# A change to a kernel

A Trainium2 kernel in Tile. Each change is traced through the code before it is run; then its result is given, and at the end why.

## The inputs

From the reference program:

~~~python
D_MODEL = 1024
BATCH = 1
SEQ = 256
DEPTH = 2
CTX_LEN = 256
GRID_W = 64
HEAD_DIM = 64
N_HEADS = 8
N_KV_HEADS = 2
GQA = N_HEADS // N_KV_HEADS
ATTN_WIDTH = N_HEADS * HEAD_DIM
KV_WIDTH = N_KV_HEADS * HEAD_DIM
WINDOW = 128
ATTN_BLOCK = 128
ATTN_SCALE = HEAD_DIM ** -0.5
ROPE_BASE = 10000.0
CONV_WIDTH = D_MODEL // 4
GM_WIDTH = D_MODEL // 4
GM_GROUPS = 4
GM_HEAD = GM_WIDTH // GM_GROUPS
CHUNK = 128
MIX_WIDTH = ATTN_WIDTH + CONV_WIDTH + GM_WIDTH
IN_WIDTH = ATTN_WIDTH + 2 * KV_WIDTH + 3 * CONV_WIDTH + 2 * GM_WIDTH
SPLIT_POINTS = (ATTN_WIDTH,
                ATTN_WIDTH + KV_WIDTH,
                ATTN_WIDTH + 2 * KV_WIDTH,
                ATTN_WIDTH + 2 * KV_WIDTH + CONV_WIDTH,
                ATTN_WIDTH + 2 * KV_WIDTH + 2 * CONV_WIDTH,
                ATTN_WIDTH + 2 * KV_WIDTH + 3 * CONV_WIDTH,
                ATTN_WIDTH + 2 * KV_WIDTH + 3 * CONV_WIDTH + GM_WIDTH)
N_GROUPS = 4
EXP_PER_GROUP = 8
TOP_K = 2
MOE_BLOCK = 128
def setup_inputs(seed=0):
    out = dict(first_inputs(seed))
    for name, value in second_inputs(seed + 1).items():
        if name != "x":
            out[name + "_2"] = value
    return out
def setup_inputs(seed=0):
    import zlib
    import numpy as np
    out = dict(_drawn_inputs(seed))
    spreads = {}
    factors = {'attn_sink': 8.0,
     'gm_bs': 5.396,
     'b_rg': 6.98,
     'b_re': 3.906,
     'swa_sinks_2': 8.0,
     'ssm_norm_w_2': 3.565,
     'norm_xq_w_2': 8.0,
     'norm_mem_w_2': 8.0}
    for name, (base, spread) in spreads.items():
        noise = np.random.default_rng([zlib.crc32(name.encode()), seed]).standard_normal(out[name].shape)
        drawn = base * np.exp(spread * noise) if base else spread * noise
        out[name] = __import__('jax').numpy.asarray(drawn.astype(out[name].dtype))
    for name, factor in factors.items():
        out[name] = (out[name] * factor).astype(out[name].dtype)
    return out
~~~

## The kernel

This version passes the check below. Parts that the changes do not touch are left out, as marked.

~~~python
# ... lines 1 to 6 stand in the diff
from concourse import mybir
from concourse.bass import ds
import concourse._compat as _compat
def _warn_once_fixed(msg, *args, **kwargs):
    pass
_compat.warn_once_per_call_stack = _warn_once_fixed
# ... lines 13 to 15 left out
BF = mybir.dt.bfloat16
# ... lines 17 to 20 left out
PSUM = bass.MemoryType.PSUM
DRAM = bass.MemoryType.DRAM
P = 128
D = 1024
KD = 8
S = 256
# ... lines 27 to 30 left out
NE = 32
# ... lines 32 to 36 left out
def make_plan(caps, order):
    lists = {"b": [], "m": [], "s": []}
    p = 0
    while p < len(caps):
# ... lines 41 to 44 left out
        else:
            n = P // c
            assert caps[p:p + n] == [c] * n
            lists["m" if c == 64 else "s"].append((c, list(range(p, p + n)), 0))
            p += n
    groups, blocks, stages = [], [], []
    for i, pat in enumerate(order):
        ids = list(range(len(groups), len(groups) + len(pat)))
        groups += [lists[ch].pop(0) for ch in pat]
        blocks.append(ids)
# ... lines 55 to 61 left out
def constants():
# ... lines 63 to 97 left out
    row, colp = (t // 64).astype(f), (t % 64).astype(f)
    ang = np.zeros((P, S), f)
    for d in range(P):
        pos = row if d % 64 < 32 else colp
# ... lines 102 to 111 left out
class Stream:
# ... lines 113 to 144 left out
    def push_kn(self, src, ks, n, level=0, queue=None):
        per = self.UNIT // n
        for k0 in range(0, ks, per):
            kk = min(per, ks - k0)
            def fn(t, k0=k0, kk=kk):
                with queue or ExitStack():
                    i = (self.nc.gpsimd if queue else self.nc.sync).dma_start(
                        t[:, :kk * n].rearrange("p (k f) -> p k f", k=kk),
                        src[k0 * P:(k0 + kk) * P].rearrange("(k p) f -> p k f", p=P)).ins
# ... lines 154 to 156 left out
    def push_ex(self, src, reg, k0, per, n):
        def fn(t):
            r = reg()
            self.last = self.nc.sync.dma_start(
                t[:, :per * n].rearrange("p (k f) -> p k f", k=per),
                src[ds(r, 1), k0 * P:(k0 + per) * P, :].rearrange("o (k p) f -> p (o k) f", p=P)).ins
        self.push(fn, 2)
    def get_kn(self, ks, n):
        per = self.UNIT // n
        units, views = [], []
        for k0 in range(0, ks, per):
            u = self.get()
            units.append(u)
            for k in range(min(per, ks - k0)):
                views.append(u[0][:, k * n:(k + 1) * n])
        return views, units
class Pair:
    def __init__(self, hi, lo):
        self.hi, self.lo = hi, lo
    def __getitem__(self, ix):
        return Pair(self.hi[ix], self.lo[ix])
class Kern:
# ... lines 179 to 189 left out
    def ev(self, out, in_, scale=None, bias=None, eng=None):
        nc = self.nc
        n = in_.free_size()
        if eng is None:
            eng = "act" if self.ld["act"] <= self.ld["dve"] else "dve"
        self.ld[eng] += n + 150
        if eng == "act":
            if scale is None and bias is None:
                nc.scalar.copy(out, in_)
            else:
                nc.scalar.activation(out, in_, AF.Identity, scale=1.0 if scale is None else scale,
                                     bias=0.0 if bias is None else bias)
        else:
            if scale is None and bias is None:
                nc.vector.tensor_copy(out, in_)
            elif bias is None:
                nc.vector.tensor_scalar(out, in_, scale, None, op0=OP.mult)
            else:
                nc.vector.tensor_scalar(out, in_, scale, bias, op0=OP.mult, op1=OP.add)
    def pt(self, tag="mm", shape=None, dt=F32):
        return self.ps.tile(shape or [P, 512], dt, name=self.nm("ps" + tag), tag=tag,
                            bufs={"mm": 4, "t": 2, "s": 2}[tag])
    def mm(self, out, lhsT, rhs, start, stop):
        return self.nc.tensor.matmul(out, lhsT, rhs, start=start, stop=stop).ins
# ... lines 214 to 220 stand in the diff
        if hi_eng == "act":
            self.nc.scalar.copy(out.hi, src)
        else:
            self.nc.vector.tensor_copy(out.hi, src)
        e = self.nc.vector if eng == "dve" else self.nc.gpsimd
        e.tensor_tensor(out.lo, src, out.hi.bitcast(F32), op=OP.subtract)
# ... lines 227 to 229 left out
    def get_split(self, n=256):
        ws = self.ws
        u = ws.get()
        if self.wsp:
            p = self.pair(self.wsp, [P, ws.UNIT], "wsplit", bufs=2)
        else:
            p = Pair(*(self.wb.tile([P, ws.UNIT], F32R, name=self.nm("wsplit"), tag=f"ws1_{self.wbi + z}", bufs=1)
                       for z in range(2)))
            self.wbi = 2 - self.wbi
        self.split(p, u[0], eng="dve")
        ws.done([u])
        return [p[:, k * n:(k + 1) * n] for k in range(ws.UNIT // n)]
# ... lines 242 to 244 left out
    def setup(self, es):
        nc, tc = self.nc, self.tc
        a = self.a
        cp = es.enter_context(tc.tile_pool(name="const", bufs=1))
# ... lines 249 to 270 left out
        self.identb = cp.tile([P, P], BF, name="identb")
        nc.vector.tensor_copy(self.identb, self.ident)
        self.mask = cp.tile([P, 3, P], BF, name="maskb")
# ... lines 274 to 287 left out
        ps = self.pt("s")
# ... lines 289 to 292 left out
    def ln_stats(self, pool, x):
# ... lines 294 to 297 left out
        mv = pool.tile([P, 2], F32, name=self.nm("bnmv"), tag="bnmv", bufs=4)
# ... lines 299 to 314 left out
        ps = self.pt("s")
# ... lines 316 to 318 left out
    def push_cols(self, w, c0, c1, level=0):
        for c in range(c0, c1, 256):
            self.ws.push_kn(w[:, c:c + 256], KD, 256, level)
# ... lines 322 to 331 left out
    def ada_chunk(self, l, n, pool):
        nc = self.nc
        ps = self.pt("mm")
# ... lines 335 to 340 left out
        self.ev(part, ps)
# ... lines 342 to 347 left out
    def bcast(self, pool, outs, cols):
        nc = self.nc
        n = len(outs)
        ps = self.pt("s")
        self.tr(ps[:8 * n, :P], cols)
# ... lines 353 to 356 left out
        for i, o in enumerate(outs):
            self.bc_last = nc.gpsimd.dma_start(o, row_b(d[8 * i:8 * i + 8, :], D)).ins
    def transposed_mod(self, pool, out, xs, A, B, c):
        nc = self.nc
        for k in range(0, KD, 2):
# ... lines 362 to 366 left out
            for kk in range(2):
                self.ev(x[:, kk, :], ps[:, kk * S:(kk + 1) * S], scale=A[:, k + kk, c:c + 1],
                        bias=B[:, k + kk, c:c + 1], eng="dve" if kk else "act")
            self.split(out[:, k:k + 2, c * S:(c + 1) * S], x)
    def raw_T(self, raw, xs, c):
        for k in range(0, KD, 2):
# ... lines 373 to 376 left out
            self.ev(raw[:, k:k + 2, c * S:(c + 1) * S], ps.rearrange("p (k t) -> p k t", k=2))
    def apply_mod(self, out, raw, A, B, k):
        for c in range(2):
            x = raw[:, k, c * S:(c + 1) * S]
            self.ev(x, x, scale=A[:, k, c:c + 1], bias=B[:, k, c:c + 1], eng="dve" if c else "act")
            self.split(out[:, k, c * S:(c + 1) * S], x, eng="pool" if k % 2 and not c else "dve")
    def fm(self, w, j, hT, n0, n1):
        ps = self.pt("mm")
        for k in range(KD):
            self.mm3(ps[:, :n1 - n0], w[k][:, j * P:(j + 1) * P], hT[:, k, n0:n1], k == 0, k == KD - 1)
        return ps[:, :n1 - n0]
# ... lines 388 to 394 stand in the diff
        t = pool.tile([P, S], F32, name=self.nm("ropet"), tag="ropet", bufs=2)
        nc.scalar.copy(t, ps)
        pr = self.pt("t")
        self.mm(pr[:, :S], R, t, True, True)
# ... lines 399 to 403 left out
    def softmax_pair(self, pool, sps, nk, scale, sink, P_out):
        nc = self.nc
        nh = len(sps)
        sm = lambda s: pool.tile([P, nh], F32, name=self.nm(s), tag=s, bufs=3)
        mx = sm("mx")
        for i, s in enumerate(sps):
            nc.vector.reduce_max(mx[:, i:i + 1], s[:, :nk], axis=AX.X)
        nm = sm("nm")
        if sink is not None:
            m = sm("m")
            nc.vector.scalar_tensor_tensor(m, mx, scale, sink, op0=OP.mult, op1=OP.max)
# ... lines 415 to 418 left out
        elif isinstance(scale, tuple):
            nc.vector.tensor_tensor(nm, mx, scale[1], op=OP.mult)
        else:
            nc.vector.tensor_scalar(nm, mx, -scale, None, op0=OP.mult)
        den = sm("den")
        for i, s in enumerate(sps):
            sc = scale[0][:, i:i + 1] if isinstance(scale, tuple) else scale
            nc.scalar.activation(P_out[i], s[:, :nk], AF.Exp, scale=sc, bias=nm[:, i:i + 1],
                                 accum_out=den[:, i:i + 1])
        rd = sm("rd")
        if sink is not None:
            nc.vector.tensor_tensor(den, den, es, op=OP.add)
# ... lines 431 to 437 stand in the diff
        k0 = keys[0] * P
        po = self.pt("s")
        pov = po.rearrange("p (c q) -> p c q", c=4)
        for kv in range(2):
            PT = pool.tile([P, nk, 2, 2, P], F32, name=self.nm("PT"), tag="PT", bufs=1)
            for cc in range(2):
                c = 2 * kv + cc
                sps = []
                for par in range(2):
                    b = 64 * par
# ... lines 448 to 457 stand in the diff
                for g0 in range(0, nk, 2):
                    g1 = min(nk, g0 + 2)
                    tp = self.pt("t")
                    for i in range(g0, g1):
                        for par in range(2):
                            o = ((i - g0) * 2 + par) * P
                            self.tr(tp[:, o:o + P], Pt[:, par, i * P:(i + 1) * P])
                    self.ev(PT[:, g0:g1, :, cc, :],
                            tp[:, :(g1 - g0) * 2 * P].rearrange("p (i r q) -> p i r q", r=2, q=P))
            for i, kt in enumerate(keys):
                for par in range(2):
                    b = 64 * par
                    self.mm(pov[b:b + 64, 2 * kv:2 * kv + 2, :], v[:, kt, 64 * kv:64 * kv + 64],
                            PT[:, i, par, :, :], i == 0, i == nk - 1)
        if gate is None:
            self.ev(out, pov)
        else:
            o = pool.tile([P, 4, P], F32, name=self.nm("ogate"), tag="ogate", bufs=1)
            nc.vector.tensor_tensor(o, pov, gate, op=OP.mult)
            self.split(out, o, eng="pool")
    def block1_layer(self, l, acc, hT, fill, after):
# ... lines 479 to 481 left out
        N = NT * P
        es = ExitStack()
        e2 = ExitStack()
        mp = e2.enter_context(tc.tile_pool(name=f"mix{l}", bufs=1))
        mixT = mp.tile([P, KD, N], F32, name=f"mixT{l}")
# ... lines 487 to 495 left out
        self.dense_in(l, last, NT, hT, fill, mixT)
# ... lines 497 to 502 left out
        if last:
            self.km = self.s2_es.enter_context(self.rpool("km"))
            mT = self.km.tile([P, KD, S], F32, name="memT", tag="K1", bufs=1)
# ... lines 506 to 513 left out
        tok = self.pair(es.enter_context(self.rpool(f"tokp{l}")), [P, NT, D], f"tok{l}")
        G2 = lp.tile([P, 1 if last else 2, D], F32, name=f"G2_{l}")
# ... lines 516 to 530 left out
    def dense_in(self, l, last, NT, hT, fill, mixT):
        nc, tc, a = self.nc, self.tc, self.a
        N = NT * P
        pq = nc.scalar if last else nc.sync
        with ExitStack() as es:
            dp = es.enter_context(self.rpool(f"din{l}"))
            c1 = dp.tile([P, 896], F32, name=f"c1_{l}")
# ... lines 538 to 546 left out
            get_split = lambda: pre.pop(0) if pre else self.get_split()
            sinkB = dp.tile([P, 8], F32, name=f"sinkB{l}")
            pq.dma_start(sinkB, row_b(a["attn_sink"][l], 8))
            with self.rpool(f"att{l}") as ap_:
                qT = dp.tile([P, 4, N], F32, name=f"qT{l}")
                kT = dp.tile([P, 512], F32, name=f"kT{l}")
# ... lines 553 to 636 left out
                for t in range(NT):
                    bs = dp.tile([P, 6], F32, name=self.nm("gbs"), tag="gbs", bufs=2)
                    nc.vector.bn_stats(bs, gv[:, t, :])
                    mv = dp.tile([P, 2], F32, name=self.nm("gmv"), tag="gmv", bufs=2)
# ... lines 641 to 672 left out
    def dense_out(self, l, last, NT, acc, mixT, wr, br, lgc, lbc, logits, tok, G2, mid):
# ... lines 674 to 677 left out
        with tc.tile_pool(name=f"dout{l}", bufs=1) as dp:
# ... lines 679 to 685 left out
            cols = dp.tile([P, 3, nw, KD], F32, name=f"rowc{l}")
# ... lines 687 to 763 left out
    def dense_out_tail(self, l, t, dp, acc, st, A, B, lin, lg, lb, pl, logits, tok, end):
        nc = self.nc
        z = acc[t]
        mv = dp.tile([P, 2], F32, name=self.nm("bnmv"), tag="bnmv", bufs=4)
# ... lines 768 to 774 left out
        nc.scalar.activation(z, z, AF.Identity, scale=rs, bias=nb)
# ... lines 776 to 784 left out
    def route(self, pool, lg, NT, M, gate):
# ... lines 786 to 810 left out
        m1, _, oh1 = first_max(el, self.w8, 8)
# ... lines 812 to 819 left out
        def gates():
# ... lines 821 to 839 left out
    def plan(self, pool, rp, NT, M, gate):
        nc = self.nc
        N = NT * P
# ... lines 843 to 885 left out
        pos = pool.tile([P, NT, NE], F32, name=self.nm("pos"))
# ... lines 887 to 940 left out
    def moe(self, l, NT, lp, tok, logits, acc, G2):
        nc, tc, a = self.nc, self.tc, self.a
        groups, blocks, stages = self.plans[NT]
        with (self.rpool if NT == 2 else lambda n: tc.tile_pool(name=n, bufs=1))(f"rt{l}") as rp:
            M = rp.tile([P, NT, NE], F32, name=f"M{l}")
            gate = rp.tile([P, NT, NE], F32, name=f"gate{l}")
            for ll, n in self.ADA_RT[l]:
                self.ada_chunk(ll, n, rp)
            gates = self.route(rp, logits, NT, M, gate)
# ... lines 950 to 961 left out
        if l:
            self.k0 = self.km.tile([P, KD, S], F32, name="mkT0", tag="K0", bufs=1)
# ... lines 964 to 981 left out
    def moe_main(self, l, NT, pl, tok, acc, G2):
        nc, tc = self.nc, self.tc
        N = NT * P
        groups, blocks, stages = self.plans[NT]
        who = (0, 0, 1, 1)[:NT]
        with tc.tile_pool(name=f"moeb{l}", bufs=1) as mp, tc.tile_pool(name=f"moe{l}", bufs=1) as mp0:
            T = lambda shape, tag, bufs, dt=F32: (mp0 if tag in ("xT", "G", "gcol") else mp).tile(
                shape, dt, name=self.nm(tag), tag=tag, bufs=bufs)
            def prep(b):
# ... lines 991 to 1014 left out
                def gates():
# ... lines 1016 to 1067 left out
            for si, (b, z, g) in enumerate(stages):
# ... lines 1069 to 1113 left out
                if not any(zz == "B" and bb == b for bb, zz, _ in stages[si:]) and b + 1 < len(blocks):
                    if not any(zz == "C" and bb == b and not any(z3 == "B" and b3 == b for b3, z3, _ in stages[x:])
                               for x, (bb, zz, _) in enumerate(stages[:si])):
                        nxt = prep(b + 1)
# ... lines 1118 to 1143 left out
    def fallback(self, l, NT, pl, tok, acc, G2, T):
# ... lines 1145 to 1147 left out
        with tc.If(fv > 0):
# ... lines 1149 to 1152 left out
            nc.vector.tensor_tensor(ov, pl["pos"], self.cap[NT][:, None, :].to_broadcast([P, NT, NE]), op=OP.is_ge)
# ... lines 1154 to 1164 left out
            with tc.For_i(0, NE, 1) as e:
# ... lines 1166 to 1169 left out
                def product(src, k, c, lhs, ps, first, last):
                    w = T([P, 512], "hT", 2)
                    nc.sync.dma_start(w, a[src][l][ds(e, 1), k * P:(k + 1) * P, c].rearrange("o p f -> p (o f)"))
                    for t in range(NT):
                        tp = self.pt("t")
                        self.tr(tp[:, 0:P], lhs(t))
                        xT = T([P, 512], "yh0", 1)[:, 0:P]
# ... lines 1177 to 1204 left out
    def ln_z(self, pool, r):
        rs, nb = self.ln_stats(pool, r)
        self.nc.scalar.activation(r, r, AF.Identity, scale=rs, bias=nb)
    def ln2(self, l, acc):
        nc, tc, a = self.nc, self.tc, self.a
        with tc.tile_pool(name=f"ln2_{l}", bufs=1) as dp:
            lg = dp.tile([P, D], F32, name=f"lng2_{l}")
            nc.scalar.dma_start(lg, row_b(a["ln2_g"][l], D))
            lb = dp.tile([P, D], F32, name=f"lnb2_{l}")
            nc.scalar.dma_start(lb, row_b(a["ln2_b"][l], D))
# ... lines 1215 to 1222 left out
    def rms_recip(self, pool, ss):
# ... lines 1224 to 1229 left out
        nc.scalar.activation(sd, ss, AF.Sqrt, bias=self.epsc, scale=1.0 / D)
# ... lines 1231 to 1233 left out
    def norm_T(self, hT, xs, ssq, wcol):
        nc = self.nc
        with self.rpool(self.nm("ntmp")) as tp:
            dg = []
            for t in range(2):
# ... lines 1239 to 1241 left out
                dg.append(d)
            for k in range(0, KD, 2):
                self.scaled_T(hT, xs, wcol, k, lambda o, i, t: self.mm(o, i, dg[t], True, True))
    def scaled_T(self, hT, xs, wcol, k, tr):
        nc = self.nc
        ps = self.pt("t")
# ... lines 1248 to 1250 left out
        for kk in range(2):
            o, p_ = hT[:, k + kk, :], ps[:, kk * S:(kk + 1) * S]
            w = wcol[:, k + kk:k + kk + 1]
            if not isinstance(o, Pair):
                nc.scalar.activation(o, p_, AF.Copy, scale=w)
                continue
            nc.scalar.activation(o.hi, p_, AF.Copy, scale=w)
            nc.vector.scalar_tensor_tensor(o.lo, p_, w, o.hi.bitcast(F32), op0=OP.mult, op1=OP.subtract)
    def push_block2(self, l):
        a = self.a
        w = a["w_in_2"][l]
        cols = lambda n, l: self.push_cols(a[n][l], 0, D)
        if l == 0:
            cols("w_mv_2", 0)
        self.push_cols(w, 0, 2816)
# ... lines 1266 to 1277 stand in the diff
            xp = pool or es.enter_context(self.rpool(f"memx{l}"))
            xs, ssq = [], []
            if pool:
                m = self.km.tile([P, 2, D], F32, name="memx0", tag="K0", bufs=1)
                nc.scalar.dma_start(m, a["mem_2"][0].rearrange("(t p) d -> p t d", p=P))
                xs = [m[:, t, :] for t in range(2)]
            else:
                with self.tc.issue_after(self.ws.last):
                    for t in range(2):
                        x = xp.tile([P, D], F32, name=self.nm("memx"))
                        nc.sync.dma_start(x, a["mem_2"][0, t * P:(t + 1) * P, :])
                        xs.append(x)
            for x in xs:
# ... lines 1291 to 1293 left out
                ssq.append(q)
            self.norm_T(mT, xs, ssq, self.prm[l]["nmw"] if wcol is None else wcol)
    def mem_k0(self, mT, mkT, us):
        for u in us:
            w, units = self.k0w[u]
            with self.tc.issue_after(self.pe_marks[u]) if u in [0, 1] else ExitStack():
                for j in range(2):
# ... lines 1301 to 1303 left out
                    self.ev(mkT[:, 2 * u + j, :], ps[:, :S], eng="act")
            self.ws.done(units)
    def mem_v0(self, mT, mv):
        for u in range(4):
            w, units = self.ws.get_kn(KD, 256)
            for t in range(2):
                ps = self.pt("mm")
                for k in range(KD):
# ... lines 1312 to 1324 stand in the diff
    def log1p_exp_neg_abs(self, pool, x, shape):
        nc = self.nc
        T = lambda n: pool.tile(shape, F32, name=self.nm(n), tag=n, bufs=1)
        e, w, ln, mk = T("lpe"), T("lpw"), T("lpl"), T("lpm")
        nc.vector.scalar_tensor_tensor(e, x, -1.0, x, op0=OP.mult, op1=OP.max)
        nc.scalar.activation(e, e, AF.Exp, scale=-1.0)
# ... lines 1331 to 1340 left out
    def params2_load(self, sp):
        nc, a = self.nc, self.a
        self.small = deque()
        load = lambda o, i: self.small.append(lambda: nc.sync.dma_start(o, i))
        self.c2 = sp.tile([P, 896], F32, name="c2")
        load(self.c2, a["cst_2"])
        self.prm = []
        for l in range(2):
            r = {}
            rows = r["rows"] = sp.tile([P, P], F32, name=f"rows{l}", tag=f"rows{l}", bufs=1)
# ... lines 1351 to 1359 left out
            def rowb(n, k):
                t = sp.tile([P, k], F32, name=self.nm(n))
                load(t, row_b(a[n][l], k))
                return t
            r["sinkB"] = rowb("swa_sinks_2", 8)
            dtb = r["dtb"] = sp.tile([P, 24], F32, name=f"dtb{l}")
# ... lines 1366 to 1368 left out
            dsk = r["dsk"] = sp.tile([P, 8], F32, name=f"dsk{l}")
            for par in range(2):
                src = a["d_skip_2"][l]
                load(dsk[64 * par:64 * par + 64, :],
                     bass.AP(tensor=src.tensor, offset=src.offset + par, ap=[[0, 64], [2, 8]]))
            self.prm.append(r)
    def params2(self, sp):
        nc, a = self.nc, self.a
        c2 = self.c2
        trif = sp.tile([P, S], F32, name="trif")
        nc.vector.tensor_copy(trif, self.tri[:, 0:S])
        sel3 = sp.tile([P, 24], BF, name="sel3")
        nc.vector.tensor_scalar(sel3, self.iota[:, 0:24], self.rcol[:, 2:3], None, op0=OP.is_equal)
        rsc = sp.tile([P, 1], F32, name="rsc")
        nc.vector.tensor_scalar(rsc, self.rcol[:, 2:3], 7.5, -9.0, op0=OP.is_lt, op1=OP.mult)
        nc.vector.tensor_scalar(rsc, rsc, 1.0, None, op0=OP.add)
        for l, r in enumerate(self.prm):
# ... lines 1386 to 1390 left out
            cols = sp.tile([P, n], F32, name=f"prm{l}")
# ... lines 1392 to 1405 left out
    def gates2(self, l, hT, dp):
        nc, r = self.nc, self.prm[l]
        fd = dp.tile([P, 2, 24], F32, name=f"fd{l}")
        ps = self.pt("s")
# ... lines 1410 to 1412 left out
        self.ev(fdT, ps[0:32, 0:S])
        ps = self.pt("s")
# ... lines 1415 to 1430 left out
        ps = self.pt("s")
# ... lines 1432 to 1436 left out
        dst = dp.tile([P, 16], F32, name=f"dst{l}")
        nc.vector.tensor_tensor(dst, ps[:, 32:48], nacs[:, 0, :], op=OP.add)
        nc.scalar.activation(dst, dst, AF.Exp)
        ps = self.pt("s")
        row = lambda i: L[:, i].rearrange("p r c -> p (r c)")
# ... lines 1442 to 1446 left out
        c3 = dp.tile([96, S], BF, name=f"c3{l}")
        nc.vector.tensor_copy(c3, x)
        part = dp.tile([96, S], BF, name=f"c3p{l}")
        nc.vector.tensor_tensor(x, x, c3, op=OP.subtract)
        nc.vector.tensor_copy(part, x)
        nc.gpsimd.tensor_copy(c3[32:64], part[32:64])
        nc.vector.tensor_tensor(x, x, part, op=OP.subtract)
        nc.gpsimd.tensor_copy(c3[64:96], x[64:96])
        return dt, nacs, dst, c3
    def row_of(self, l, h, n=P):
        return self.prm[l]["sel3"][0:96, h:h + 1].to_broadcast([96, n])
    def block2_layer(self, l, xs, ssq, start):
        nc, tc = self.nc, self.tc
        r = self.prm[l]
        with ExitStack() as es:
            ma = es.enter_context(self.rpool(f"b2m{l}"))
            mixA = self.pair(ma, [P, 8, S], f"mixA{l}")
            with ExitStack() as e2:
                dp = e2.enter_context(self.rpool(f"b2d{l}"))
                eh, e3 = ExitStack(), ExitStack()
                hT = self.pair(eh.enter_context(self.rpool(f"b2h{l}")), [P, KD, S], "h2T")
                self.norm_T(hT, xs, [q[:, 0:1] for q in ssq] if start else ssq, r["wmix"])
                if start:
                    start()
                gates = self.gates2(l, hT, dp)
# ... lines 1472 to 1482 stand in the diff
                e3.close()
                em = ExitStack()
                mp = em.enter_context(tc.tile_pool(name=f"ma{l}", bufs=1))
                hT = self.pair(mp, [P, KD, S], "hqT")
                dp = e2.enter_context(self.rpool(f"b2o{l}"))
                for u in range(4):
                    w = self.get_split()
                    for t in range(2):
                        ps = self.tm(w, self.mixB, t, 0, 256)
# ... lines 1492 to 1497 left out
    def swa_proj(self, l, hT, dp):
        nc, r = self.nc, self.prm[l]
        R, C, Sn = r["R"], r["C"], r["Sn"]
        qT = dp.tile([P, 4, S], F32, name=f"sqT{l}")
        kd = dp.tile([P, 2, S], F32, name=f"skd{l}")
        v = dp.tile([P, 2, P], F32, name=f"sv{l}")
        sg = dp.tile([P, 4, S], F32, name=f"sg{l}")
        for u in range(2):
            w = self.get_split()
            for j in range(2):
                self.rope(dp, qT[:, 2 * u + j, :], self.fm(w, j, hT, 0, S), R, C, Sn)
        kT = dp.tile([P, S], F32, name=f"skT{l}")
        w = self.get_split()
        self.rope(dp, kT, self.fm(w, 0, hT, 0, S), R, C, Sn)
        for q in range(2):
            ps = self.pt("t")
            self.mm(ps[:, :S], r["dup"][q], kT, True, True)
            self.ev(kd[:, q, :], ps[:, :S])
        vT = dp.tile([P, S], F32, name=f"svT{l}")
        self.ev(vT, self.fm(w, 1, hT, 0, S))
        ps = self.pt("t")
        for t in range(2):
            self.tr(ps[:, t * P:(t + 1) * P], vT[:, t * P:(t + 1) * P])
        self.ev(v.rearrange("p t f -> p (t f)"), ps[:, :S])
        for u in range(2):
            w = self.get_split()
# ... lines 1524 to 1556 stand in the diff
        for qb in range(2):
            nk = qb + 1
            po = self.pt("s")
            pov = po.rearrange("p (c q) -> p c q", c=4)
            for c in range(4):
# ... lines 1562 to 1573 stand in the diff
                for i in range(nk):
                    for par in range(2):
                        self.tr(tp[:, (i * 2 + par) * P:(i * 2 + par + 1) * P], Pt[:, par, i * P:(i + 1) * P])
                PT = dp.tile([P, nk, 2, P], F32, name=self.nm("fPT"), tag="fPT", bufs=2)
                self.ev(PT.rearrange("p i r q -> p (i r q)"), tp[:, :nk * 2 * P])
                for i in range(nk):
                    for par in range(2):
                        self.mm(pov[64 * par:64 * par + 64, c, :], v[:, i, (2 * c + par) * 64:(2 * c + par + 1) * 64],
                                PT[:, i, par, :], i == 0, i == nk - 1)
            o = dp.tile([P, 4, P], F32, name=self.nm("fo"), tag="fo", bufs=1)
            nc.vector.tensor_tensor(o, pov, sg[:, :, qb * P:(qb + 1) * P], op=OP.mult)
            self.split(mixT[:, 4:8, qb * P:(qb + 1) * P], o, eng="pool")
    def ssm_proj(self, l, hT, dp):
# ... lines 1587 to 1598 stand in the diff
                ps = self.fm(w, j, hT, 0, S)
                x = dp.tile([P, S + 3], F32, name=self.nm("cvu"), tag="cvu", bufs=2)
                nc.gpsimd.memset(x[:, 0:3], 0.0)
                nc.scalar.copy(x[:, 3:S + 3], ps)
                y = dp.tile([P, S], F32, name=self.nm("cvy"), tag="cvy", bufs=2)
                nc.scalar.activation(y, ps, AF.Identity, scale=cw[:, 36 + i:37 + i], bias=cbias[:, i:i + 1])
                for tap in range(3):
# ... lines 1606 to 1612 stand in the diff
        dsk, wssm = r["dsk"], r["wssm"]
        mixB = self.mixB = self.pair(es.enter_context(self.rpool(f"mixB{l}")), [P, 8, S], f"mixB{l}")
        dp = e3.enter_context(self.rpool(f"ssc{l}"))
        xd = dp.tile([P, 2, D], F32, name=f"xd{l}")
        for t in range(2):
            for h in range(2):
                ps = self.pt("t")
                for k in range(4):
                    self.tr(ps[:, k * P:(k + 1) * P], xT[:, 4 * h + k, t * P:(t + 1) * P])
# ... lines 1622 to 1625 left out
        ps = self.pt("t")
        for g in range(2):
            self.tr(ps[:, g * P:(g + 1) * P], xT[:, 8 + g, 0:P])
        bt = dp.tile([P, 2, P], F32, name=f"bt{l}")
        self.ev(bt.rearrange("p g n -> p (g n)"), ps[:, :2 * P])
        xd2 = []
        for g in range(2):
            x = dp.tile([P, 8, 64], F32, name=self.nm("xd2"), tag="dM", bufs=3)
            nc.gpsimd.tensor_tensor(x, xd[:, 0, g * 512:(g + 1) * 512].rearrange("p (h d) -> p h d", h=8),
                                    dst[:, 8 * g:8 * g + 8][:, :, None].to_broadcast([P, 8, 64]), op=OP.mult)
            xd2.append(x)
        cbT = dp.tile([P, 2, 2, P], F32, name=f"cbT{l}")
        ps = self.pt("t")
        for t in range(2):
            for g in range(2):
                o = (2 * t + g) * P
                self.mm(ps[:, o:o + P], xT[:, 8 + g, t * P:(t + 1) * P], xT[:, 10 + g, t * P:(t + 1) * P], True, True)
        self.ev(cbT.rearrange("p t g l -> p (t g l)"), ps)
        stt = dp.tile([P, 2, 512], F32, name=f"state{l}")
        for g in range(2):
            ps = self.pt("mm")
            self.mm(ps, bt[:, g, :], xd2[g].rearrange("p h d -> p (h d)"), True, True)
            self.ev(stt[:, g, :], ps)
        pss = self.pt("s")
        def decay(c):
            g = c // 4
            pd = self.pt("mm")
            for par in range(2):
                o = par * S
                self.mm(pd[:, o:o + S], self.row_of(l, 8 + 2 * c + par), c3, True, False)
                for t in range(2):
                    self.mm(pd[:, o + t * P:o + (t + 1) * P], self.identb, self.mask[:, 1, :], False, t == 1)
            M = dp.tile([P, 2, 2, P], F32, name=self.nm("dM"), tag="dM", bufs=3)
            for par in range(2):
                for t in range(2):
                    h = 2 * c + par
                    nc.scalar.activation(M[:, par, t, :], pd[:, (2 * par + t) * P:(2 * par + t + 1) * P], AF.Exp,
# ... lines 1663 to 1665 left out
        nxt = decay(0)
        for c in range(8):
            g = c // 4
            M, nxt = nxt, decay(c + 1) if c < 7 else None
            if c % 2 == 0:
                w = self.get_split()
            py = self.pt("mm")
            for t in range(2):
                for par in range(2):
                    h = 2 * c + par
                    self.mm(py[64 * par:64 * par + 64, t * P:(t + 1) * P], xd[:, t, h * 64:(h + 1) * 64],
                            M[:, par, t, :], True, True)
            pe = self.pt("t")
            for par in range(2):
                self.mm(pe[64 * par:64 * par + 64, 0:P], self.row_of(l, 8 + 2 * c + par, 64), c3[:, P:S], True, True)
            self.mm(pe[:, P:2 * P], stt[:, g, (c % 4) * P:(c % 4 + 1) * P], xT[:, 10 + g, P:S], True, True)
# ... lines 1682 to 1685 left out
            nc.vector.scalar_tensor_tensor(y, xT[:, c, :], dsk[:, c:c + 1], py[:, 0:S], op0=OP.mult, op1=OP.add)
            nc.vector.tensor_tensor(y[:, P:S], y[:, P:S], E, op=OP.add)
            o = zg[:, c, :]
            nc.gpsimd.tensor_tensor(o, o, y, op=OP.mult)
            m = mixB[:, c, :]
            nc.scalar.activation(m.hi, o, AF.Copy, scale=wssm[:, c:c + 1])
            nc.vector.scalar_tensor_tensor(m.lo, o, wssm[:, c:c + 1], m.hi.bitcast(F32), op0=OP.mult, op1=OP.subtract)
# ... lines 1693 to 1697 left out
            ps = self.tm(w, mixA, t, 0, 256)
            o = xs[t][:, u * 256:(u + 1) * 256]
            nc.vector.tensor_tensor(o, o, ps, op=OP.add)
        for t in range(2):
            nc.vector.reduce_sum(rb[:, t:t + 1], pss[:, 8 * t:8 * t + 8], axis=AX.X)
        nc.scalar.activation(rb, rb, AF.Sqrt, scale=1.0 / 1024, bias=self.epsc)
        nc.vector.reciprocal(rb, rb)
    def mem_attention(self, l, xs, ssq, dp, hT):
# ... lines 1706 to 1718 stand in the diff
            nc.vector.tensor_scalar(sc[1], sc[0], -1.0, None, op0=OP.mult)
            qT = dp.tile([P, KD, S], F32, name=f"mqT{l}")
            for u in range(4):
                w = self.get_split()
# ... lines 1723 to 1735 stand in the diff
                for m in range(2):
                    for qb in range(2):
                        self.tr(tp[:, m * S + qb * P:m * S + (qb + 1) * P], Pt[:, qb, m * P:(m + 1) * P])
                PT = dp.tile([P, 2, S], F32, name=self.nm("mPT"), tag="mPT", bufs=2)
                self.ev(PT.rearrange("p m q -> p (m q)"), tp)
                po = self.pt("s")
                for d in range(2):
                    for m in range(2):
                        self.mm(po[:, d * S:(d + 1) * S], mv[:, m, h * S + d * P:h * S + (d + 1) * P], PT[:, m, :],
                                m == 0, m == 1)
# ... lines 1746 to 1753 stand in the diff
                    ps = self.tm(w, oT, t, 0, 256)
# ... lines 1755 to 1760 stand in the diff
        nc, a, tc = self.nc, self.a, self.tc
        with ExitStack() as es:
            self.kp = es.enter_context(self.rpool("kv"))
            self.kv = [(self.k0, self.kp.tile([P, 2, D], F32, name="mv0", tag="mv", bufs=1))]
            ssq = [self.kp.tile([P, 4], F32, name=f"ssq{t}") for t in range(2)]
# ... lines 1766 to 1769 left out
            def start():
                self.mem_v0(self.mT, self.kv[0][1])
            self.block2_layer(0, xs, ssq, start)
            self.block2_layer(1, xs, ssq, None)
            with self.rpool("fin") as fp:
                fw = fp.tile([P, D], F32, name="fw")
                nc.gpsimd.dma_start(fw, row_b(a["final_norm_w_2"], D))
                for t in range(2):
                    rs = self.rms_recip(fp, ssq[t])
                    o = fp.tile([P, D], F32, name=f"fo{t}")
# ... lines 1780 to 1783 left out
def body(tc, a, stop=None):
    nc = tc.nc
    k = Kern(tc, a)
    with ExitStack() as es:
        k.dr = es.enter_context(tc.tile_pool(name="dr", bufs=1, space=DRAM))
        k.ps = es.enter_context(tc.tile_pool(name="ps", bufs=1, space=PSUM))
# ... lines 1790 to 1797 left out
        acc = [xp.tile([P, D], F32, name=f"xs{t}") for t in range(2)]
        ec = ExitStack()
        cp = ec.enter_context(tc.tile_pool(name="xc", bufs=1))
        acc += [cp.tile([P, D], F32, name=f"cs{t}") for t in range(2)]
        for i, n in enumerate(("x", "x", "ctx", "ctx")):
            nc.sync.dma_start(acc[i], a[n][0, (i % 2) * P:(i % 2 + 1) * P, :])
        k.push_dense(0, 0)
        def fill0(hT, pre):
            with k.rpool("xin") as xp:
                raw = xp.tile([P, KD, 512], F32, name="xraw")
                for n in range(4):
                    k.ada_chunk(0, n, xp)
                    if n == 3:
                        pre.append(k.get_split())
# ... lines 1812 to 1817 left out
        nxt = {}
# ... lines 1819 to 1865 left out
~~~

## The check

Each version is built for the chip and then run in the instruction-level simulator with its race detector on. The run must end, and the outputs must be finite and agree with the reference within bounds. A version can fail by a data race, a semaphore race, a deadlock, NaN or inf, wrong values, a read of memory that it has not written, or a refusal by the build. The simulator fills memory that was never written with NaN and refuses most reads of bytes that still belong to an earlier tile. Tile gives a tile its slot at its first write; tiles of one tag take their slots in the order in which the code first writes them, while other ready work may be reordered; a deadlock over slots is found when the kernel is built.

## Change 1, to the kernel above

~~~diff
--- before.py
+++ after.py
@@ -1,6 +1,7 @@
 import math
 from collections import deque
 from contextlib import ExitStack
+from functools import partial
 import numpy as np
 import concourse.bass as bass
 import concourse.tile as tile
@@ -214,7 +215,7 @@
     def mm3(self, out, lhsT, rhs, start, stop):
         self.mm(out, lhsT.hi, rhs.hi, start, False)
         self.mm(out, lhsT.hi, rhs.lo, False, False)
-        self.mm(out, lhsT.lo, rhs.hi, False, stop)
+        return self.mm(out, lhsT.lo, rhs.hi, False, stop)
     def pair(self, pool, shape, name, bufs=1):
         return Pair(*(pool.tile(shape, F32R, name=self.nm(name + z), tag=name + z, bufs=bufs) for z in "hl"))
     def split(self, out, src, eng="dve", hi_eng="act"):
@@ -388,7 +389,7 @@
     def tm(self, w, hT, t, c0, c1):
         ps = self.pt("mm")
         for k in range(KD):
-            self.mm3(ps[:, :c1 - c0], hT[:, k, t * P:(t + 1) * P], w[k][:, c0:c1], k == 0, k == KD - 1)
+            self.pe_last = self.mm3(ps[:, :c1 - c0], hT[:, k, t * P:(t + 1) * P], w[k][:, c0:c1], k == 0, k == KD - 1)
         return ps[:, :c1 - c0]
     def rope(self, pool, out, ps, R, C, Sn):
         nc = self.nc
@@ -431,7 +432,7 @@
         nc.vector.reciprocal(rd, den)
         for i in range(nh):
             nc.vector.tensor_scalar(P_out[i], P_out[i], rd[:, i:i + 1], None, op0=OP.mult)
-    def gqa_attention(self, pool, qT, kdup, v, q0, keys, masks, sinkB, scale, out, gate=None):
+    def gqa_attention(self, pool, qT, kdup, v, q0, keys, masks, sinkB, scale, out, gate=None, more=None):
         nc = self.nc
         nk = len(keys)
         assert keys == list(range(keys[0], keys[0] + nk))
@@ -448,10 +449,13 @@
                     ps = self.pt("mm")
                     self.mm(ps[:, :nk * P], qT[b:b + 64, c, q0:q0 + P],
                             kdup[b:b + 64, kv, k0:k0 + nk * P], True, not masks)
+                    sps.append(ps)
+                for ps in sps:
                     for i, (pos, m) in enumerate(masks.items()):
                         self.mm(ps[:, pos * P:(pos + 1) * P], self.identb, self.mask[:, m, :], False,
                                 i == len(masks) - 1)
-                    sps.append(ps)
+                if more:
+                    more.popleft()()
                 Pt = pool.tile([P, 2, nk * P], F32, name=self.nm("Pt"), tag="Pt", bufs=2)
                 self.softmax_pair(pool, sps, nk * P, scale, None if sinkB is None else sinkB[:, 2 * c:2 * c + 2],
                                   [Pt[:, i, :] for i in range(2)])
@@ -1266,12 +1270,13 @@
         self.push_cols(w, 2824, 5896)
         for h in range(2):
             self.push_cols(a["w_out_2"][l][h * D:(h + 1) * D], 0, D)
+        cols("w_mq_2", l)
         if l == 0:
             cols("w_mk_2", 1)
-        cols("w_mq_2", l)
+            self.push_cols(a["w_mv_2"][1], 0, 768)
+        cols("w_mo_2", l)
         if l == 0:
-            cols("w_mv_2", 1)
-        cols("w_mo_2", l)
+            self.push_cols(a["w_mv_2"][1], 768, D)
     def mem_T(self, l, mT, pool=None, wcol=None):
         nc, a = self.nc, self.a
         with ExitStack() as es:
@@ -1312,13 +1317,13 @@
                     self.mm(ps[:, :S], mT[:, k, t * P:(t + 1) * P], w[k], k == 0, k == KD - 1)
                 self.ev(mv[:, t, u * 256:(u + 1) * 256], ps[:, :S])
             self.ws.done(units)
-    def mem_k(self, hT, mkT):
-        for u in range(4):
+    def mem_k(self, hT, mkT, us):
+        for u in us:
             w = self.get_split()
             for j in range(2):
                 self.ev(mkT[:, 2 * u + j, :], self.fm(w, j, hT, 0, S))
-    def mem_v(self, hT, mv):
-        for u in range(4):
+    def mem_v(self, hT, mv, us):
+        for u in us:
             w = self.get_split()
             for t in range(2):
                 self.ev(mv[:, t, u * 256:(u + 1) * 256], self.tm(w, hT, t, 0, 256))
@@ -1472,11 +1477,15 @@
                 fx = eh.enter_context(self.rpool(f"fox{l}"))
                 with tc.tile_pool(name=f"swa{l}", bufs=1) as sp:
                     sw = self.swa_proj(l, hT, sp)
-                    self.swa_attention(sw, sp, r["sinkB"], mixA)
-                    fo = self.fox_proj(l, hT, fx)
+                    fo, more = self.fox_proj(l, hT, fx)
+                    self.swa_attention(sw, sp, r["sinkB"], mixA, more)
+                    while more:
+                        more.popleft()()
                 sp = e3.enter_context(tc.tile_pool(name=f"ssm{l}", bufs=1))
-                self.fox_attention(l, fo, gates[3], fx, mixA)
-                zg, xT = self.ssm_proj(l, hT, sp)
+                zg, xT, more = self.ssm_proj(l, hT, sp)
+                self.fox_attention(l, fo, gates[3], fx, mixA, more)
+                while more:
+                    more.popleft()()
                 eh.close()
                 rb = dp.tile([P, 2], F32, name=f"rb{l}")
                 self.ssm(l, zg, xT, gates, e2, e3, xs, mixA, rb)
@@ -1524,33 +1533,31 @@
             for j in range(2):
                 nc.scalar.activation(sg[:, 2 * u + j, :], self.fm(w, j, hT, 0, S), AF.Silu)
         return qT, kd, v, sg
-    def swa_attention(self, sw, dp, sinkB, mixT):
+    def swa_attention(self, sw, dp, sinkB, mixT, more):
         qT, kd, v, sg = sw
         for qb in range(2):
             self.gqa_attention(dp, qT, kd, v, qb * P, [0] if qb == 0 else [0, 1],
                                {0: 0} if qb == 0 else {0: 2, 1: 0}, sinkB, 64 ** -0.5,
-                               mixT[:, 0:4, qb * P:(qb + 1) * P], gate=sg[:, :, qb * P:(qb + 1) * P])
+                               mixT[:, 0:4, qb * P:(qb + 1) * P], gate=sg[:, :, qb * P:(qb + 1) * P], more=more)
     def fox_proj(self, l, hT, dp):
         nc = self.nc
         qk = self.km.tile([P, KD, S], F32, name=f"fqk{l}", tag="K0" if l else "K1", bufs=1)
         qT, kT = qk[:, 0:4, :], qk[:, 4:8, :]
         v = dp.tile([P, 2, 512], F32, name=f"fv{l}")
         sg = dp.tile([P, 4, S], F32, name=f"fg{l}")
-        for dstT in (qT, kT):
-            for u in range(2):
-                w = self.get_split()
-                for j in range(2):
-                    self.ev(dstT[:, 2 * u + j, :], self.fm(w, j, hT, 0, S))
-        for u in range(2):
+        def fm(u, evict):
+            w = self.get_split()
+            for j in range(2):
+                evict(2 * u + j, self.fm(w, j, hT, 0, S))
+        def tm(u):
             w = self.get_split()
             for t in range(2):
                 self.ev(v[:, t, u * 256:(u + 1) * 256], self.tm(w, hT, t, 0, 256))
-        for u in range(2):
-            w = self.get_split()
-            for j in range(2):
-                nc.scalar.activation(sg[:, 2 * u + j, :], self.fm(w, j, hT, 0, S), AF.Silu)
-        return qT, kT, v, sg
-    def fox_attention(self, l, fo, c3, dp, mixT):
+        parts = [partial(fm, u, lambda i, ps, dst=dst: self.ev(dst[:, i, :], ps)) for dst in (qT, kT) for u in range(2)]
+        parts += [partial(tm, u) for u in range(2)]
+        parts += [partial(fm, u, lambda i, ps: nc.scalar.activation(sg[:, i, :], ps, AF.Silu)) for u in range(2)]
+        return (qT, kT, v, sg), deque(parts)
+    def fox_attention(self, l, fo, c3, dp, mixT, more):
         nc = self.nc
         qT, kT, v, sg = fo
         sc = 64 ** -0.5
@@ -1562,12 +1569,14 @@
                 sps = []
                 for par in range(2):
                     b = 64 * par
-                    h = 2 * c + par
                     ps = self.pt("mm")
                     self.mm(ps[:, :nk * P], qT[b:b + 64, c, qb * P:(qb + 1) * P], kT[b:b + 64, c, 0:nk * P], True, False)
-                    self.mm(ps[:, :nk * P], self.row_of(l, h), c3[:, 0:nk * P], False, False)
+                    sps.append(ps)
+                for par, ps in enumerate(sps):
+                    self.mm(ps[:, :nk * P], self.row_of(l, 2 * c + par), c3[:, 0:nk * P], False, False)
                     self.mm(ps[:, qb * P:nk * P], self.identb, self.mask[:, 0, :], False, True)
-                    sps.append(ps)
+                if more:
+                    more.popleft()()
                 Pt = dp.tile([P, 2, nk * P], F32, name=self.nm("fPt"), tag="fPt", bufs=2)
                 self.softmax_pair(dp, sps, nk * P, sc, None, [Pt[:, i, :] for i in range(2)])
                 tp = self.pt("t")
@@ -1587,12 +1596,12 @@
         nc, r = self.nc, self.prm[l]
         cw, cbias = r["cw"], r["cbias"]
         zg = dp.tile([P, 8, S], F32, name=f"zg{l}")
-        for u in range(4):
+        xT = dp.tile([P, 12, S], F32, name=f"xT{l}")
+        def gate(u):
             w = self.get_split()
             for j in range(2):
                 nc.scalar.activation(zg[:, 2 * u + j, :], self.fm(w, j, hT, 0, S), AF.Silu)
-        xT = dp.tile([P, 12, S], F32, name=f"xT{l}")
-        for u in range(6):
+        def conv(u):
             w = self.get_split()
             for j in range(2):
                 i = 2 * u + j
@@ -1606,7 +1615,7 @@
                     nc.vector.scalar_tensor_tensor(y, x[:, tap:tap + S], cw[:, 12 * tap + i:12 * tap + i + 1], y,
                                                    op0=OP.mult, op1=OP.add)
                 nc.scalar.activation(xT[:, i, :], y, AF.Silu)
-        return zg, xT
+        return zg, xT, deque([partial(gate, u) for u in range(4)] + [partial(conv, u) for u in range(6)])
     def ssm(self, l, zg, xT, gates, es, e3, xs, mixA, rb):
         nc, r = self.nc, self.prm[l]
         dt, nacs, dst, c3 = gates
@@ -1706,13 +1715,13 @@
         nc = self.nc
         mkT, mv = self.kv[l]
         with ExitStack() as es:
+            more = lambda h: None
             if l == 0:
                 kp = es.enter_context(self.tc.tile_pool(name="mem1", bufs=1))
                 m1 = self.pair(kp, [P, KD, S], "memT1")
                 self.mem_T(1, m1)
-                self.kv.append((self.km.tile([P, KD, S], F32, name="mkT1", tag="K1", bufs=1), None))
-            if l == 0:
-                self.mem_k(m1, self.kv[1][0])
+                k1 = self.km.tile([P, KD, S], F32, name="mkT1", tag="K1", bufs=1)
+                more = lambda h: self.mem_k(m1, k1, [h])
             sc = [dp.tile([P, 2], F32, name=f"msc{l}{i}") for i in range(2)]
             for t in range(2):
                 nc.vector.tensor_scalar(sc[0][:, t:t + 1], self.rms_recip(dp, ssq[t]), 1.0 / 16, None, op0=OP.mult)
@@ -1723,13 +1732,17 @@
                 for j in range(2):
                     self.ev(qT[:, 2 * u + j, :], self.fm(w, j, hT, 0, S))
             oT = self.pair(dp, [P, KD, S], "hqT")
+            def scores(h):
+                ps = self.pt("mm")
+                for qb in range(2):
+                    for d in range(2):
+                        self.mm(ps[:, qb * S:(qb + 1) * S], qT[:, 2 * h + d, qb * P:(qb + 1) * P],
+                                mkT[:, 2 * h + d, :], d == 0, d == 1)
+                return [ps[:, 0:S], ps[:, S:2 * S]]
+            nxt = scores(0)
             for h in range(4):
-                sps = []
-                for qb in range(2):
-                    ps = self.pt("mm")
-                    for d in range(2):
-                        self.mm(ps[:, :S], qT[:, 2 * h + d, qb * P:(qb + 1) * P], mkT[:, 2 * h + d, :], d == 0, d == 1)
-                    sps.append(ps)
+                sps, nxt = nxt, scores(h + 1) if h < 3 else None
+                more(h)
                 Pt = dp.tile([P, 2, S], F32, name=self.nm("mPt"), tag="mPt", bufs=2)
                 self.softmax_pair(dp, sps, S, tuple(sc), None, [Pt[:, i, :] for i in range(2)])
                 tp = self.pt("t")
@@ -1746,8 +1759,9 @@
                 o = Pair(*(z[:, 2 * h:2 * h + 2, :].rearrange("p d q -> p (d q)") for z in (oT.hi, oT.lo)))
                 self.split(o, po)
             if l == 0:
-                self.kv[1] = (self.kv[1][0], self.kp.tile([P, 2, D], F32, name="mv1", tag="mv", bufs=1))
-                self.mem_v(m1, self.kv[1][1])
+                v1 = self.kp.tile([P, 2, D], F32, name="mv1", tag="mv", bufs=1)
+                self.kv.append((k1, v1))
+                self.mem_v(m1, v1, range(3))
             for u in range(4):
                 w = self.get_split()
                 for t in range(2):
@@ -1755,6 +1769,9 @@
                     o = xs[t][:, u * 256:(u + 1) * 256]
                     nc.vector.tensor_tensor(o, o, ps, op=OP.add)
                     self.square_sum(dp, o, ssq[t][:, u:u + 1])
+            if l == 0:
+                with self.tc.issue_after(self.pe_last):
+                    self.mem_v(m1, v1, range(3, 4))
     def block2_prepare(self):
         self.params2(self.sp2)
     def block2(self, xs, out):
~~~

### Trace

1. The hunks in order.
- The `partial` import, the return value of `mm3` and `self.pe_last` in `tm` are bookkeeping.
- `gqa_attention`: both score matmuls go first, then the mask matmuls, then one `more` part; tag "mm" (4 slots), `wsplit`.
- `push_block2`: new weight order in the stream `ws`.
- `mem_k`, `mem_v`: take a list of units.
- `block2_layer`: `fox_proj` parts run inside `swa_attention`, `ssm_proj` parts inside `fox_attention`; pools `fox`, `swa`, `ssm`, `km`.
- `swa_attention`, `fox_proj`, `ssm_proj`: work deferred into deques.
- `fox_attention`: matmuls regrouped, one part per (qb, c).
- `mem_attention`: `k1` filled per head, `scores` puts both query blocks in one "mm" tile one head ahead, `mem_v` split 3 + 1, `issue_after(self.pe_last)`.

2. Does the stream order still match the gets? Each `push_cols` unit is 256 columns and `get_split` takes one unit. Layer 0 pushes mq (4), mk1 (4), mv1 columns 0..768 (3), mo (4), mv1 columns 768..1024 (1). The gets are qT u=0..3, `more(h)` for h=0..3, `mem_v(range(3))`, the mo loop (4), `mem_v(range(3, 4))`. The counts agree: 4, 4, 3, 4, 1. `mem_v` with u=3 writes `mv[:, t, 768:1024]`, the columns pushed last. Layer 1 pushes mq, mo and gets the same. In the mixer, `swa_attention` and `fox_attention` take no weights, so gets stay swa (5), fox (8), ssm (10). The order is closed.

3. Do the deques drain? `gqa_attention` pops once per (kv, cc), 4 per call, 2 calls, 8 parts: exactly empty. `fox_attention` pops 2×4 = 8 of 10 parts, and `while more` runs `conv(4)` and `conv(5)` before `eh.close()` releases `hT`. Block 1 passes `more=None`. The lambda binds `dst=dst`, so qT and kT each get their own parts. All of `qT, kT, v, sg` are written before `fox_attention` reads them.

4. Can the "mm" slots deadlock? In `gqa_attention` one trip writes A, B (scores), then C, D (`fm` or `tm` j=0,1): four live tiles, four slots. C and D are released by their evictions, A and B by the Exp in `softmax_pair`, which needs no further "mm" tile. The next trip's tiles need slots that A, B, C or D held, and all four are freed by earlier code. `fox_attention` has the same count; `conv` reads `ps` twice on ScalarE and frees it. In `mem_attention`: S0, then S1, C0, D0 at h=0 (four live); at h=1 S1, S2, C1, D1; at h=3 S3, C3, D3. No trip needs a fifth slot.

5. Regrouped accumulation in `gqa_attention` and `fox_attention`: par 0 and par 1 have separate tiles, thus separate banks. The start matmul of par 1 clears bits only in its own bank, so `identb`/`mask` and `row_of`/`c3` matmuls accumulate on par 0's scores. The interleaved `fm` groups come after the stop and use other tiles. The two row tiles (b=0, b=64) now issue back to back, but into different banks, which is the safe form.

6. `scores(h)` in one bank. A [P, 512] fp32 tile is 2 KiB, one bank. qb=0 writes columns 0..255 with d=0 start, d=1 stop; qb=1 writes 256..511 with its own start. The Trainium skill, "PSUM — Partial Sum Buffer", states that a first matmul clears the written bits of the whole bank but not the data. Group 0 is finished before group 1 starts, so no partial sum is overwritten. Both operands use 128 partitions, so no row tiles are involved.

7. Do two engines now meet in that bank? `reduce_max` on VectorE reads both halves; the Exp on ScalarE reads them with `bias=nm[:, i:i + 1]`, and `nm` is computed from the whole `mx`, so both VectorE reads complete first. `s[:, :nk]` on `ps[:, S:2 * S]` gives 256 columns, in bounds. Tile also serializes same-bank pairs within one tile.

8. Tag K1 and K0 in `km`, one slot each. Layer 0: `fqk0` (K1) is now first written inside `swa_attention`. The previous K1 tile is `memT`, whose readers `mem_v0` run in `start()`, earlier in code. `k1` (K1) is first written at h=0 of `mem_attention`, after `fox_attention` finished with `fqk0`; layer 0's scores read `self.k0` (K0), a different slot. Layer 1: `fqk1` takes K0 after `mem_attention(0)` has read `k0`, and `scores` reads `k1`, all eight chunks written by h=0..3. No cycle forms.

9. Tag "mv", one slot. `v1` is first written after the h loop, whose matmuls are the last readers of `mv0`. Columns 768..1024 are written at the end of layer 0, before layer 1 reads `mv[:, m, h * S + ...]` at h=3. `self.kv.append((k1, v1))` precedes `self.kv[1]`. `m1` stays live because the last `mem_v` is inside `with ExitStack() as es`.

10. `issue_after(self.pe_last)`: `pe_last` is the last matmul of `self.tm(w, oT, t, 0, 256)` at u=3, t=1. The argument is evaluated before the block, so reassignment inside does not matter. The edge runs from earlier to later TensorE code. With `wsplit` at two slots, the last mv unit waits on readers of mo unit 2, earlier still. No cycle.

11. `oT = self.pair(dp, ..., "hqT")` against `hT`: `dp` is `b2o`, `hT` lives in `mp`, and `hT` is last read by the qT loop. `mem_k` reads `m1`. The move of mk after mq does not cross these.

12. SBUF space. `zg` (8 KiB) and `xT` (12 KiB) plus `cvu`, `cvy` (about 4 KiB) are now live with fox's `v`, `sg`, `fPt`, `fPT`, `fo`. The pool `ssm{l}` was already entered before `fox_attention` and `fx` closed only at `eh.close()`, so pool lifetimes and sizes do not change. `fox{l}` was already open during `swa{l}`. `mem1` keeps its scope and contents. `rpool` and `Stream.get` are among the lines left out; the total cannot be formed, and growth by pool scope is nil.

13. ScalarE neighbours: Silu now sits between Exp calls. The Trainium skill, "ScalarE: Activation LUTs", states that the compiler places a table load before any activation that needs one, so this costs time only. `ev` chooses only ScalarE or VectorE for PSUM sources; the GpSimd `memset` writes SBUF `x`.

14. Weighing. Stream order, slot counts, accumulation groups and first writes all close on printed lines. The riskiest new access is the shared bank in `scores`, closed by `d == 0, d == 1` finishing each group before the next start, followed by the four-of-four use of "mm", closed by `softmax_pair` needing no "mm" tile. The remaining doubt is a slot deadlock or space refusal in unseen pool code. The forecast is a pass.

Verdict before the run: it passes the check (chance of passing: 80 in 100).

### Result

The version passed the check.

## Why change 1 passed

A near version failed with a data race:

~~~text
PsumBankConflict: PSUM bank conflict (core 0): PE WRITE(psmm_179_1012) and the earlier PE WRITE(psmm_179_1012) both use PSUM bank 3, partitions 0-31, and nothing orders them: the earlier instruction is PE instruction #413 and engine PE is only synchronized with PE instructions through #385. PSUM collision: two Tensor Engine matmuls from different row tiles (stationary operands at SBUF partitions 0 and 64, tiling mode 64x128) write the same PSUM bank quadrant (partitions 0-127 and 0-127) without ordering. The PE array runs different row tiles of one tiling mode concurrently; on trn2 this is NRT error 1004 (PSUM_COLLISION) at 4 or more fp32 columns per matmul and silently wrong sums at 1-2 col [cut]
~~~

From that version to this one (the hunks that bear on the fault; 7 others are left out):

~~~diff
--- before.py
+++ after.py
@@ -439,29 +440,21 @@
         po = self.pt("s")
         pov = po.rearrange("p (c q) -> p c q", c=4)
-        pack = nk <= 2
-        def scores(c):
-            bank = None
-            sps = []
-            for par in range(2):
-                b = 64 * par
-                o = par * nk * P if pack else 0
-                if not o:
-                    bank = self.pt("mm")
-                ps = bank[:, o:o + nk * P]
-                self.mm(ps, qT[b:b + 64, c, q0:q0 + P], kdup[b:b + 64, c // 2, k0:k0 + nk * P], True, not masks)
-                for i, (pos, m) in enumerate(masks.items()):
-                    self.mm(ps[:, pos * P:(pos + 1) * P], self.identb, self.mask[:, m, :], False, i == len(masks) - 1)
-                sps.append(ps)
-            return sps
-        ahead = pack or True
-        nxt = scores(0) if ahead else None
         for kv in range(2):
             PT = pool.tile([P, nk, 2, 2, P], F32, name=self.nm("PT"), tag="PT", bufs=1)
             for cc in range(2):
                 c = 2 * kv + cc
-                if ahead:
-                    sps, nxt = nxt, scores(c + 1) if c < 3 else None
-                else:
-                    sps = scores(c)
+                sps = []
+                for par in range(2):
+                    b = 64 * par
+                    ps = self.pt("mm")
+                    self.mm(ps[:, :nk * P], qT[b:b + 64, c, q0:q0 + P],
+                            kdup[b:b + 64, kv, k0:k0 + nk * P], True, not masks)
+                    sps.append(ps)
+                for ps in sps:
+                    for i, (pos, m) in enumerate(masks.items()):
+                        self.mm(ps[:, pos * P:(pos + 1) * P], self.identb, self.mask[:, m, :], False,
+                                i == len(masks) - 1)
+                if more:
+                    more.popleft()()
                 Pt = pool.tile([P, 2, nk * P], F32, name=self.nm("Pt"), tag="Pt", bufs=2)
                 self.softmax_pair(pool, sps, nk * P, scale, None if sinkB is None else sinkB[:, 2 * c:2 * c + 2],
@@ -1571,19 +1566,16 @@
             po = self.pt("s")
             pov = po.rearrange("p (c q) -> p c q", c=4)
-            def scores(c):
-                bank = self.pt("mm")
+            for c in range(4):
                 sps = []
                 for par in range(2):
                     b = 64 * par
-                    h = 2 * c + par
-                    ps = bank[:, par * nk * P:(par + 1) * nk * P]
-                    self.mm(ps, qT[b:b + 64, c, qb * P:(qb + 1) * P], kT[b:b + 64, c, 0:nk * P], True, False)
-                    self.mm(ps, self.row_of(l, h), c3[:, 0:nk * P], False, False)
+                    ps = self.pt("mm")
+                    self.mm(ps[:, :nk * P], qT[b:b + 64, c, qb * P:(qb + 1) * P], kT[b:b + 64, c, 0:nk * P], True, False)
+                    sps.append(ps)
+                for par, ps in enumerate(sps):
+                    self.mm(ps[:, :nk * P], self.row_of(l, 2 * c + par), c3[:, 0:nk * P], False, False)
                     self.mm(ps[:, qb * P:nk * P], self.identb, self.mask[:, 0, :], False, True)
-                    sps.append(ps)
-                return sps
-            nxt = scores(0)
-            for c in range(4):
-                sps, nxt = nxt, scores(c + 1) if c < 3 else None
+                if more:
+                    more.popleft()()
                 Pt = dp.tile([P, 2, nk * P], F32, name=self.nm("fPt"), tag="fPt", bufs=2)
                 self.softmax_pair(dp, sps, nk * P, sc, None, [Pt[:, i, :] for i in range(2)])
~~~

The most fragile place is the score matmuls of `gqa_attention` and `fox_attention`. With `b = 64 * par`, their stationary operands `qT[b:b + 64, ...]` start at partitions 0 and 64. These are two row tiles, and the change issues them back to back. What keeps them right is `ps = self.pt("mm")` inside `for par in range(2)`: each row tile has its own live tile, so its own bank.

The rule stands in the message and in the Trainium skill, "PSUM — Partial Sum Buffer": matmuls from different row tiles of one tiling mode must not write the same PSUM bank quadrant without ordering.

The near version put both row tiles into one tile: `if not o: bank = self.pt("mm")` under `pack = nk <= 2`, and `bank[:, par * nk * P:(par + 1) * nk * P]` in `fox_attention`. The message names one tile, `psmm_179_1012`, on both sides, with stationary operands at partitions 0 and 64. It does not name the call. The pair is likely in `gqa_attention` with empty `masks`; such a call is not printed, and `swa_attention` always passes masks.

This version has `scores(h)` in `mem_attention`, which also shares a bank; whether the near version had it is not shown. There both operands span 128 partitions, so there is no second row tile, and `d == 0, d == 1` ends each group before the next start. Behaviour on a chip: not run.

The trace in hindsight. Step 5 decided it: "The two row tiles (b=0, b=64) now issue back to back, but into different banks". That is the property the near version broke. Step 14 ranked the bank of `scores` and the "mm" count as the riskiest places and left this pair out. A claim of step 14 is false: it says that first writes "all close on printed lines", while steps 8 and 11 rest on lines that are left out. The last sentence of step 7 holds for two different engines; two TensorE writes get queue order alone, which is what the near version ran into. The pass settles the doubts of step 14: no slot deadlock and no space refusal. Step 12 rested on `rpool`, which is left out. Step 8 took `self.mT` to be `memT` and step 10 took `wsplit` at two slots; the lines that set `self.mT` and `self.wsp` are left out. Step 11 stated that `dp` is `b2o`, but the call of `mem_attention` is left out, and `oT` carries the same name "hqT" as `hT` in `mp`, so the two may share slots; in either case the qT loop, the last reader of `hT`, comes before the first write of `oT`.

To carry over. When score matmuls are regrouped or packed to save PSUM slots, check where each stationary operand starts: matmuls of one tiling mode from partitions 0 and 64 that write the same PSUM quadrants and that nothing orders need separate PSUM banks. Full 128-partition groups may share a bank on disjoint columns if each group stops before the next starts.
